# A change to a kernel

A Trainium2 kernel in Tile. Each change is traced through the code before it is run; then its result is given, and at the end why.

## The inputs

From the reference program:

~~~python
D_MODEL = 1024
BATCH = 1
SEQ = 256
DEPTH = 2
GRID_W = 64
CTX_LEN = 256
N_BRANCH = 3
MIX_W = 512
SHORT_CONV = 4
DN_H = 4
DN_DK = 128
DN_DV = MIX_W // DN_H
DN_W = DN_H * DN_DK
DN_CHUNK = 64
LRU_W = MIX_W
LRU_G = 8
LRU_BS = LRU_W // LRU_G
LRU_C = 8.0
DA_H = 4
DA_D = 64
DA_DV = MIX_W // DA_H
DA_QW = DA_H * 2 * DA_D
ATTN_BLOCK = 128
ROPE_BASE = 10000.0
ROPE_NF = DA_D // 4
D_FF = -(-8 * D_MODEL // (3 * 256)) * 256
SPLIT = (DN_W, DN_W, DN_H * DN_DV, DN_H * DN_DV, 2 * DN_H, 2 * DN_H, LRU_W, LRU_W, DA_QW, DA_QW, DA_H * DA_DV, N_BRANCH * D_MODEL)
IN_COLS = sum(SPLIT)
kernel_name = 'hybrid_gdn_rglru_diffattn_prefix_dit'
_first_inputs = setup_inputs
_narrow_inputs = setup_inputs
~~~

The reference program's inputs, by name, type and shape:

~~~text
x: float32 [1, 256, 1024]
c: float32 [1, 1024]
ctx: float32 [1, 256, 1024]
c_ctx: float32 [1024]
w_mod: float32 [2, 1024, 6144]
b_mod: float32 [2, 6144]
norm_mix: float32 [2, 1024]
norm_ffn: float32 [2, 1024]
w_in: float32 [2, 1024, 7696]
dn_conv: float32 [2, 4, 1536]
dn_a_log: float32 [2, 2, 4]
dn_dt_bias: float32 [2, 2, 4]
dn_norm: float32 [2, 128]
lru_conv_w: float32 [2, 4, 512]
lru_conv_b: float32 [2, 512]
lru_wa: float32 [2, 2, 8, 64, 64]
lru_ba: float32 [2, 2, 512]
lru_wi: float32 [2, 2, 8, 64, 64]
lru_bi: float32 [2, 2, 512]
lru_lambda: float32 [2, 2, 512]
da_lambda: float32 [2, 4, 64]
da_norm: float32 [2, 128]
w_branch: float32 [2, 3, 512, 1024]
w_out: float32 [2, 1024, 1024]
w_ffn_gate: float32 [2, 1024, 2816]
w_ffn_up: float32 [2, 1024, 2816]
w_ffn_down: float32 [2, 2816, 1024]
norm_final: float32 [1024]
~~~

## The kernel

This version passes the check below. Parts that the changes do not touch are left out, as marked.

~~~python
import math
from contextlib import ExitStack
import numpy as np
import concourse.bass as bass
import concourse.tile as tile
from concourse import mybir
F32 = mybir.dt.float32
F32R = mybir.dt.float32r
F16 = mybir.dt.float16
AF = mybir.ActivationFunctionType
ALU = mybir.AluOpType
AX = mybir.AxisListType
PSUM = bass.MemoryType.PSUM
DRAM = bass.MemoryType.DRAM
L = 2
# ... lines 16 to 18 left out
EARLY = 6
NFIRST = 5
MB = 6
MW = 256
D = 1024
# ... lines 24 to 27 left out
LEVELS = (1, 2, 4, 8, 16, 32)
CTX, LAT, ALL = slice(0, 256), slice(256, 512), slice(0, 512)
_V = {}
_n = 0
for _name, _w in (("nm", 8), ("nf", 8), ("bm", 48), ("dcw", 48), ("lcw", 16), ("lcb", 4), ("lba", 8), ("lbi", 8),
# ... lines 33 to 35 left out
NVL = _n
_C = {"nfin": 2 * NVL, "sgn": 2 * NVL + 8, "eps6": 2 * NVL + 9, "eps5": 2 * NVL + 10, "lnh": 2 * NVL + 11,
      "lnq": 2 * NVL + 12, "one": 2 * NVL + 13, "tiny": 2 * NVL + 14, "sel": 2 * NVL + 15}
NV = 2 * NVL + 17
NF32 = 768
NK = NF32 + 2 * len(LEVELS) * 64
def _consts():
    c = np.zeros((128, NK), np.float32)
    i = np.arange(128)
    J, II = i[:, None], i[None, :]
    c[:, 0:128] = np.eye(128)
    c[:, 128:256] = 1.0
    inv = (np.float32(10000.0) ** (-np.arange(16, dtype=np.float32) / np.float32(16))).astype(np.float32)
    t = np.arange(256)
    pos = np.stack([t // 64, t % 64], 0).astype(np.float32)
    p = i % 64
    ang = (pos[p // 32] * inv[p % 16][:, None]).astype(np.float32)
    c[:, 256:512] = np.cos(ang)
    c[:, 512:768] = np.sin(ang) * np.where((p % 32) < 16, -1.0, 1.0)[:, None]
    for d in range(2):
        for n, b in enumerate(LEVELS):
            lo, hi = (J, II) if d == 0 else (II, J)
            m = -(((lo // (2 * b)) == (hi // (2 * b))) & ((lo // b) % 2 == 0) & ((hi // b) % 2 == 1)).astype(np.float32)
            if n == 0:
                m = m + np.eye(128, dtype=np.float32)
# ... lines 61 to 71 left out
def _layout(x, c, ctx, c_ctx, w_mod, b_mod, norm_mix, norm_ffn, w_in, dn_conv, dn_a_log, dn_dt_bias, dn_norm,
            lru_conv_w, lru_conv_b, lru_wa, lru_ba, lru_wi, lru_bi, lru_lambda, da_lambda, da_norm, w_branch, w_out,
            w_ffn_gate, w_ffn_up, w_ffn_down, norm_final):
    a = {}
    h = np.concatenate([ctx[0], x[0]], 0)
    a["hin"] = np.ascontiguousarray(h.T.reshape(8, 128, T).transpose(1, 0, 2))
    cc = np.zeros((128, 8, 32), np.float32)
# ... lines 79 to 85 stand in the diff
    for l in range(L):
        def put(name, val):
            vec[:, l * NVL + _V[name]:][:, :val.shape[1]] = val
        put("nm", fm(norm_mix[l]))
        put("nf", fm(norm_ffn[l]))
        put("bm", fm(b_mod[l]))
        put("dcw", dn_conv[l].reshape(4, 12, 128).transpose(2, 1, 0).reshape(128, 48))
        put("lcw", lru_conv_w[l].reshape(4, 4, 128).transpose(2, 1, 0).reshape(128, 16))
# ... lines 94 to 99 left out
        for d in range(2):
            vec[d * 32:d * 32 + 4, l * NVL + _V["dtb"]] = dn_dt_bias[l, d]
            vec[d * 32:d * 32 + 4, l * NVL + _V["alog"]] = dn_a_log[l, d]
    vec[:, _C["nfin"]:][:, :8] = fm(norm_final)
    vec[:64, _C["sgn"]] = 1.0
    vec[64:, _C["sgn"]] = -1.0
    vec[:, _C["eps6"]] = 1e-6
    vec[:, _C["eps5"]] = 1e-5
    vec[:, _C["lnh"]] = math.log(0.5)
    vec[:, _C["lnq"]] = math.log(0.5) - 0.5 * math.log(128.0)
    vec[:, _C["one"]] = 1.0
    vec[:, _C["tiny"]] = 1e-30
    for m in range(2):
        vec[m::32, _C["sel"] + m] = 1.0
    a["vec"] = vec
    a["cst"] = _consts()
    a["dal"] = np.ascontiguousarray(da_lambda.reshape(L, 1, 256))
    gw = np.zeros((L, 128, 2, 2, 4, 128), np.float32)
    for n, w in enumerate((lru_wa, lru_wi)):
# ... lines 119 to 121 left out
    a["gw"] = gw.reshape(L, 128, 2048)
    w = np.zeros((L, NW, 128, 8, 128), np.float32)
    def cols(m):
        n = m.shape[1] // 128
        return m.reshape(-1, 128, n, 128).transpose(2, 1, 0, 3)
    for l in range(L):
        wi = w_in[l]
        ab = np.zeros((D, 128), np.float32)
# ... lines 130 to 133 left out
        for at, c0, n in ((W_K, 512, 4), (W_Q, 0, 4), (W_V, 1024, 4), (W_LX, 2064, 4), (W_DQ, 3088, 4), (W_DK, 3600, 4),
                          (W_DV, 4112, 4), (W_Z, 1536, 4), (W_LY, 2576, 4), (W_G, 4624, 24)):
            w[l, at:at + n] = cols(wi[:, c0:c0 + n * 128])
        br = w_branch[l].reshape(3, 4, 128, 4, 2, 128)
        w[l, W_BR:W_BR + 12] = br.transpose(3, 0, 2, 4, 1, 5).reshape(12, 128, 8, 128)
# ... lines 139 to 141 left out
        dn = np.zeros((8, 128, 24, 128), np.float32)
        dn[:, :, :NF] = cols(w_ffn_down[l])
        w[l, W_DN:W_DN + 24] = dn.reshape(8, 128, 3, 8, 128).transpose(0, 2, 1, 3, 4).reshape(24, 128, 8, 128)
    a["w"] = w.reshape(L, NW, 128, 1024)
    return a
def build(tc, I, out, dbg=None):
    nc = tc.nc
    V, S, G, PE, SP = nc.vector, nc.scalar, nc.gpsimd, nc.tensor, nc.sync
    es = ExitStack()
    def pool(name, bufs=1, **k):
        return es.enter_context(tc.tile_pool(name=name, bufs=bufs, **k))
    cp = pool("cp")
# ... lines 154 to 157 left out
    dp = pool("dp", 1, space=DRAM)
    uid = [0]
    def nm(s):
        uid[0] += 1
        return f"{s}_{uid[0]}"
# ... lines 163 to 171 left out
    def bank(tag="dn", dt=F32):
        return banks["pool"].tile([128, 512], dt, tag=tag, name=nm(tag), bufs=banks["n"][tag])
# ... lines 174 to 181 left out
    psum(mm=2, pg=2, dn=3, md=1)
    cst = cp.tile([128, NF32], F32, name="cst")
    vec = cp.tile([128, NV], F32, name="vec")
    s_act = cp.tile([128, 8, 32], F32, name="s_act")
    ident = cst[:, 0:128]
    ones = cst[:, 128:256]
    cos, sin = cst[:, 256:512], cst[:, 512:768]
    nlv = len(LEVELS)
    id16 = cp.tile([128, 128], F16, name="id16")
    neg16 = cp.tile([128, 128], F16, name="neg16")
    idh = cp.tile([128, 64], F16, name="idh")
    def vc(l, name, j=0, n=1):
        o = l * NVL + _V[name] + j
        return vec[:, o:o + n]
    def cc(name, n=1):
        return vec[:, _C[name]:_C[name] + n]
    sel = cc("sel", 2)
    HALVES = (slice(0, 64), slice(64, 128))
    how = {"hi": [S], "lo": [V]}
    def slab(l, n, a=0, b=8, early=300):
        k = slice(a, b)
# ... lines 203 to 205 left out
        with tc.high_priority(offset=early) if early else ExitStack():
            SP.dma_start(r32[:, k], I["w"][l, n].rearrange("p (k c) -> p k c", k=8)[:, k])
        with tc.high_priority(offset=400):
            eh, el = [e.pop(0) for e in how.values()]
            (eh.copy if eh is S else eh.tensor_copy)(hi[:, k], r32[:, k])
# ... lines 211 to 214 left out
    def gemm(ps, w, ks, xs, tk, first=True, last=True):
        hi, lo = w
        n = len(ks)
        for i, k in enumerate(ks):
            xh, xl = xs[i]
            PE.matmul(ps, lhsT=hi[:, k], rhs=xh[:, tk], start=first and i == 0, stop=False)
            PE.matmul(ps, lhsT=hi[:, k], rhs=xl[:, tk], start=False, stop=False)
            PE.matmul(ps, lhsT=lo[:, k], rhs=xh[:, tk], start=False, stop=last and i == n - 1)
    def split(y, hi, lo, eng=None):
        S.copy(hi, y)
        (eng or G).tensor_tensor(lo, in0=y, in1=hi.bitcast(F32), op=ALU.subtract)
        return hi, lo
# ... lines 227 to 302 stand in the diff
    class Norm:
        def __init__(self, p, sq="nsq", rs="nrs", nsq=2, nrs=2):
            self.p, self.sq, self.rs, self.nsq, self.nrs = p, sq, rs, nsq, nrs
            self.acc = p.tile([128, 512], F32, tag="nacc", name=nm("nacc"), bufs=1)
            tc.keep_in_program_order(S.preload_act_table_set("sqrt_and_others"))
        def add(self, k, hk, tk):
            if k == 0:
                S.activation(self.acc[:, tk], hk[:, tk], AF.Square)
# ... lines 311 to 313 left out
            V.tensor_tensor(self.acc[:, tk], in0=self.acc[:, tk], in1=sq[:, tk], op=ALU.add)
        def root(self, tk):
            n = (tk.stop - tk.start) // 128
            ps = bank()
            for c in range(n):
                o = tk.start + c * 128
                PE.matmul(ps[:, c:c + 1], lhsT=self.acc[:, o:o + 128], rhs=ones[:, 0:1], start=True, stop=True)
            r = rp.tile([128, 4], F32, tag="r", name=nm("r"), bufs=2)[:, :n]
            S.activation(r, ps[:, :n], AF.Sqrt, scale=1.0 / D, bias=cc("eps6"))
            V.reciprocal(r, r)
            return r
        def close(self, tk):
            r = self.root(tk)
            n = r.shape[1]
            dg = self.p.tile([128, 512], F32, tag=self.rs, name=nm("dg"), bufs=self.nrs)
            V.tensor_tensor(dg.rearrange("p (c t) -> p c t", t=128)[:, :n], in0=ident.unsqueeze(1).to_broadcast([128, n, 128]),
                            in1=r.unsqueeze(2).to_broadcast([128, n, 128]), op=ALU.mult)
            ps = bank()
            PE.matmul(ps[:, tk], lhsT=ones, rhs=dg[:, :128 * n], start=True, stop=True)
            rs = self.p.tile([128, 512], F32, tag=self.rs, name=nm("nrs"), bufs=self.nrs)
            S.copy(rs[:, tk], ps[:, tk])
            return rs, ps
    def new_u():
        return [[up.tile([128, 512], F32R, tag=t, name=nm(t)) for t in ("uh", "ul")] for _ in range(8)]
    def modulate(u, h, rs, l, which, tk, p, tag="nt", bufs=4, ks=range(8)):
        for k in ks:
            t = p.tile([128, 512], F32, tag=tag, name=nm("nt"), bufs=bufs)
            hi, lo = u[k]
            for sl, i in ((CTX, 1), (LAT, 0)):
                if tk in (ALL, sl):
                    a = amod[l][which][:, k, i:i + 1]
                    b = modT[l][:, which * 24 + k, i:i + 1]
# ... lines 346 to 350 left out
                    else:
                        G.tensor_tensor(t[:, sl], in0=h[k][:, sl], in1=rs[:, sl], op=ALU.mult)
                        V.tensor_scalar(t[:, sl], in0=t[:, sl], scalar1=a, scalar2=b, op0=ALU.mult, op1=ALU.add)
                        S.copy(hi[:, sl], t[:, sl])
                        G.tensor_tensor(lo[:, sl], in0=t[:, sl], in1=hi.bitcast(F32)[:, sl], op=ALU.subtract)
    def by_halves(work, h, nn, l, which, tks, p, first, tag="nt", bufs=4):
        u = new_u()
        for tk in tks:
            work(tk)
            rs, _ = nn.close(tk)
            modulate(u, h, rs, l, which, tk, p, tag, bufs)
        ws = [(bank(b), slab(l, n)) for n, b in first]
# ... lines 363 to 365 left out
        return u, {n: w[0] for (n, _), w in zip(first, ws)}
    FIRST = ((W_AB, "mm"), (W_K, "pg"))
    hd = dp.tile([128, 8, 512], F32, name="hd")
    lvd = dp.tile([128, 2 * len(LEVELS) * 64], F16, name="lvd")
    def new_h():
        t = [hp.tile([128, 4, 512], F32, tag="h", name=nm("h")) for _ in range(2)]
        return [t[k // 4][:, k % 4] for k in range(8)]
    sp, done_sp = scope("st")
    s_in = sp.tile([128, 8, 32], F32, name="s_in")
    h = new_h()
    nn = Norm(sp)
    u = new_u()
    first = ("mm", "mm", "pg", "pg", "md", "dn")[:NFIRST]
    nfst = len(first)
    pre = {n: bank(b) for n, b in enumerate(first)}
    for k in range(8):
        SP.dma_start(h[k], I["hin"][:, k])
        nn.add(k, h[k], ALL)
    SP.dma_start(cst[:, 0:256], I["cst"][:, 0:256])
    SP.dma_start(s_in, I["cc"])
    SP.dma_start(vec, I["vec"])
# ... lines 387 to 400 stand in the diff
        return w32
    w32 = quarter(0)
    for i in range(4):
        whi, wlo = [sp.tile([128, nfst, 2, 128], F32R, tag=t, name=nm(t), bufs=2) for t in ("whi", "wlo")]
        for n in range(nfst):
            S.copy(whi[:, n], w32[:, n])
# ... lines 407 to 409 left out
        for n, ps in pre.items():
            gemm(ps, (whi[:, n], wlo[:, n]), range(2), u[2 * i:2 * i + 2], ALL, first=i == 0, last=i == 3)
    SP.dma_start(cst[:, 256:NF32], I["cst"][:, 256:NF32])
    done_sp()
    for l in range(L):
        full = l == 0
        W = 512 if full else 256
        TK = slice(512 - W, 512)
        O = slice(0, W)
# ... lines 419 to 422 left out
        oacc = mp.tile([128, 4, W], F32, name=nm("oacc"))
        fp, done_fp = scope("fil")
        xq, done_x = scope("cv")
        def f4(w=512, dtype=F32):
            return fp.tile([128, 4, 512], dtype, tag="f4", name=nm("f"), bufs=3)[:, :, :w]
# ... lines 428 to 430 left out
        def proj(n, tk, tag=None):
# ... lines 432 to 436 left out
            ps = bank(tag)
# ... lines 438 to 440 left out
        def rstd4(x, w, scale, bias, lnc, p):
            sq = p.tile([128, 4, 512], F32, tag="r4", name=nm("sq"), bufs=1)[:, :, :w]
            S.activation(sq, x, AF.Square)
            ps = bank()
            with tc.high_priority(offset=60):
                for j in range(4):
                    PE.matmul(ps[32 * j:32 * j + 32, :w], lhsT=ones[:, 0:32], rhs=sq[:, j], start=True, stop=True,
                              tile_position=(0, 32 * j))
            ps = ps[:, :w]
            rs = p.tile([128, 512], F32, tag="rs", name=nm("rs"), bufs=1)[:, :w]
            S.activation(rs, ps, AF.Ln, scale=scale, bias=bias)
            S.activation(rs, rs, AF.Exp, scale=-0.5, **({} if lnc is None else {"bias": lnc}))
            rd = dp.tile([4, 512], F32, tag="rd", name=nm("rd"), bufs=2)
            SP.dma_start(rd[:, :w], rs[0:128:32])
            r4 = p.tile([128, 4, 512], F32, tag="r4", name=nm("r4"), bufs=1)[:, :, :w]
            SP.dma_start(r4, rd[:, :w].partition_broadcast(128))
            return r4
        sm = cp.tile([128, 32], F32, tag="sm", name=nm("sm"), bufs=2)
        nal, sp4, dnw, daw = sm[:, 0:1], sm[:, 1:9], sm[:, 9:10], sm[:, 10:11]
        hba, hbi = sm[:, 11:19], sm[:, 19:27]
        V.tensor_scalar(dnw, in0=vc(l, "dnn"), scalar1=0.5, scalar2=None, op0=ALU.mult)
        V.tensor_scalar(daw, in0=vc(l, "dan"), scalar1=1.0 - lam0, scalar2=None, op0=ALU.mult)
        V.tensor_scalar(hba, in0=vc(l, "lba", 0, 8), scalar1=0.5, scalar2=None, op0=ALU.mult)
        V.tensor_scalar(hbi, in0=vc(l, "lbi", 0, 8), scalar1=0.5, scalar2=None, op0=ALU.mult)
# ... lines 465 to 475 left out
        dn, done_dn = scope("dn")
        pa, done_pa = scope("pa")
        WT = 520
        def tt(tag, w=512):
            return pa.tile([128, WT], F32, tag=tag, name=nm(tag), bufs={"ta": 2, "tb": 3, "tc": 2}[tag])[:, :w]
        def dt(tag, bufs, dtype=F32):
            return dn.tile([128, 4, 128], dtype, tag=tag, name=nm(tag), bufs=bufs)
        def conv(ps, w, bias, y):
            n = ps.shape[1] // 256
# ... lines 485 to 489 left out
            S.copy(xp[:, :, 1:257], pv)
# ... lines 491 to 499 left out
        spa = tt("tc", WT)
        spx = spa[:, :512]
        V.tensor_scalar(spx, in0=ab, scalar1=cc("sgn"), scalar2=vc(l, "dtb"), op0=ALU.mult, op1=ALU.add)
# ... lines 503 to 514 left out
        def l2(s, w, lnc):
            r4 = rstd4(s, w, 0.25, cc("eps6"), lnc, pa)
            for j in range(4):
                V.tensor_tensor(s[:, j], in0=s[:, j], in1=r4[:, j], op=ALU.mult)
# ... lines 519 to 522 left out
        V.tensor_scalar(spa[:, 512:], in0=vc(l, "lam", 0, 8), scalar1=-1.0, scalar2=None, op0=ALU.mult)
        S.activation(nal, vc(l, "alog"), AF.Exp)
        V.tensor_scalar(nal, in0=nal, scalar1=-1.0, scalar2=None, op0=ALU.mult)
        gr = tt("tc", WT)
        softplus(spa, [tt("ta", WT), tt("tb", WT), tt("tb", WT), gr])
        V.tensor_scalar(sp4, in0=spa[:, 512:], scalar1=-4.0, scalar2=None, op0=ALU.mult)
        gr = gr[:, :512]
        V.tensor_scalar(spx, in0=spx, scalar1=nal, scalar2=None, op0=ALU.mult)
        S.copy(gr, spx)
        rmask = tt("tb")
# ... lines 533 to 538 left out
        gd = dp.tile([8, 512], F32, tag="gd", name=nm("gd"), bufs=2)
        S.dma_start(gd[0:4], gr[0:4])
        S.dma_start(gd[4:8], gr[32:36])
        bcol = dn.tile([128, 4, 2, 4], F32, name=nm("bcol"))
        ecol = dn.tile([128, 4, 2, 4], F32, name=nm("ecol"))
        def columns():
            pt = v4(bank())
            for c in range(4):
                PE.transpose(pt[:, c], gr[:, c * 128:(c + 1) * 128], ident)
            colt = v4(tt("tb"))
            S.copy(colt, pt)
# ... lines 550 to 554 left out
        lv = dn.tile([128, 2, nlv, 64], F16, name=nm("lv"))
        lvv = lv.rearrange("p d n c -> p (d n c)")
        if l == 0:
            for o in range(0, 2 * nlv * 64, 384):
                t = tt("tb", 384)
                SP.dma_start(t, I["cst"][:, NF32 + o:NF32 + o + 384])
                S.copy(lvv[:, o:o + 384], t)
            SP.dma_start(lvd, lvv)
        else:
            SP.dma_start(lvv, lvd)
        later.append(lambda: l2(kn, 512, cc("lnh")))
        for j in range(4):
            qkv(W_Q + j, j, TK, qn, j)
        later.append(lambda: l2(qn, W, cc("lnq")))
        sv = pa.tile([128, 4, 512], F32, name=nm("sv"))
        vt = dn.tile([128, 4, 4, 128], F32, name=nm("vtok"))
        vtok = [vt[:, c] for c in range(4)]
        def to_tokens(j):
            pt = v4(bank())
            for c in range(4):
                PE.transpose(pt[:, c], sv[:, j, c * 128:(c + 1) * 128], ident)
            S.activation(vt[:, :, j], pt, AF.Copy, scale=0.5)
        gg = [[{}, {}] for _ in range(4)]
        def spans(c):
            return slice(c * 128, (c + 1) * 128), slice(c * 128 - TK.start, (c + 1) * 128 - TK.start)
        def decay(c, d, rg, er):
            g = gg[c][d]
            end = 127 if d == 0 else 0
            S.dma_start(rg, gd[4 * d:4 * d + 4, spans(c)[0]].partition_broadcast(128))
            sc = dn.tile([128, 4, 2], F32, tag="sc", name=nm("sc"), bufs=8)
# ... lines 585 to 597 left out
        lx, dq, dk = f4(), f4(), f4()
# ... lines 599 to 606 left out
        slots = []
        if not full:
            spare = mp.tile([128, 4, W], F32, name=nm("spare"))
            slots = [t[:, j] for t in (dq[:, :, W:], spare) for j in range(4)][:EARLY]
        dq = dq[:, :, O]
        for j in range(2):
            p = proj(W_LX + j, ALL)
            flush(1 - j)
            conv(p, vc(l, "lcw", 4 * j, 4), vc(l, "lcb", j), lx[:, j])
# ... lines 616 to 618 left out
        for j in range(4):
            tap(f"qn{l}", qn[:, j])
        rot[:] = ["mm"]
        done_pa()
        pa, done_pa = scope("pc")
# ... lines 624 to 629 stand in the diff
            tk, tq = spans(c)
            need_o = full or c >= 2
            for d in range(2):
                g = gg[c][d]
                if c > 0:
                    decay(c, d, v4(tt("ta")), v4(tt("tb")))
                    yield
# ... lines 637 to 639 left out
                if c > 0:
                    between(c, d, v4(tt("tc")))
                yield
            pk = v4(bank("pg"))
            for j in range(4):
                PE.matmul(pk[:, j], lhsT=kn[:, j, tk], rhs=kn[:, j, tk], start=True, stop=True)
            cb = pa.tile([128, 2, 4, 128], F32, tag="c0", name=nm("c0"), bufs=1)
            gg[c][0]["cb"] = cb
            for d in range(2):
# ... lines 649 to 653 left out
                yield
            if need_o:
                pq = v4(bank("pg"))
                for j in range(4):
                    PE.matmul(pq[:, j], lhsT=kn[:, j, tk], rhs=qn[:, j, tq], start=True, stop=True)
# ... lines 659 to 662 left out
                yield
            pt = v4(bank("pg"))
            for j in range(4):
                PE.transpose(pt[:, j], kn[:, j, tk], ident)
            for d in range(2):
                if (d, c) not in LAST:
                    g = gg[c][d]
                    g["ko"] = ct("ko", NG)
                    for j in range(4):
                        S.activation(g["ko"][:, j], pt[:, j], AF.Copy, scale=g["sc"][:, j, 1:2])
            yield
        def mm4(lhs, rhs):
            p = v4(bank())
            for j in range(4):
                PE.matmul(p[:, j], lhsT=lhs[:, j], rhs=rhs[:, j], start=True, stop=True)
            return p
        def turn(y):
            p = v4(bank("dn", F16))
            for j in range(4):
                PE.transpose(p[:, j], y[:, j], id16)
            return p
        def mmh(p, lhs, rhs, ds=(0, 1)):
            for d in ds:
                for j in range(4):
                    for n, r in enumerate(HALVES):
                        PE.matmul(p[r, d, j], lhsT=lhs[r, d, j], rhs=rhs[r, d, j], start=True, stop=True,
                                  tile_position=(64 * n, 64 * n))
        def both():
            return bank().rearrange("p (d j c) -> p d j c", d=2, j=4)
        def ch(tag, bufs=1, n=2):
            return pa.tile([128, n, 4, 64], F16, tag=tag, name=nm(tag), bufs=bufs)
        idj = idh.unsqueeze(1).to_broadcast([128, 8, 64])
        def m8(t):
            return t.rearrange("p d j c -> p (d j) c")
        yf = pa.tile([128, 2, 4, 128], F16, name=nm("yf"))
        for d in range(2):
            G.memset(yf[HALVES[1 - d], d, :, HALVES[d]], 0.0)
        def invert(c):
            cb = gg[c][0]["cb"]
            cd = ch("cd")
            for n, r in enumerate(HALVES):
                (V.tensor_copy, S.copy)[n](cd[r], cb[r, :, :, r])
            m = pa.tile([128, 2, nlv, 4, 64], F16, tag="am", name=nm("am"), bufs=1)
            for d in range(2):
                V.tensor_tensor(m[:, d], in0=cd[:, d:d + 1].to_broadcast([128, nlv, 4, 64]),
                                in1=lv[:, d].unsqueeze(2).to_broadcast([128, nlv, 4, 64]), op=ALU.mult)
            y = m[:, :, 0]
            yield
            p = both()
            for d in range(2):
                for j in range(4):
                    for n, r in enumerate(HALVES):
                        PE.matmul(p[r, d, j], lhsT=y[r, d, j], rhs=idh[r], start=True, stop=True,
                                  tile_position=(64 * n, 64 * n))
            x = ch("x16", 2)
            S.copy(x, p)
            co = ch("co", 1, 1)[:, 0]
            for d in range(2):
                S.copy(co[HALVES[d]], cb[HALVES[d], d, :, HALVES[1 - d]])
            yield
            for n in range(1, nlv):
# ... lines 724 to 727 left out
                yield
                if n < nlv - 1:
# ... lines 730 to 733 left out
                    S.copy(x, px)
                    S.copy(y, py)
                else:
                    px, py = both()[:, 0], both()
                    for d in range(2):
                        r = HALVES[d]
                        for j in range(4):
                            PE.matmul(px[r, j], lhsT=y[r, d, j], rhs=t1[r, d, j], start=True, stop=True,
                                      tile_position=(64 * d, 64 * d))
# ... lines 743 to 749 left out
            for d in range(2):
                A, B = HALVES[d], HALVES[1 - d]
# ... lines 752 to 757 left out
            for d in range(2):
                A, B = HALVES[d], HALVES[1 - d]
                for j in range(4):
                    PE.matmul(p[A, j], lhsT=t1[B, j], rhs=yf[B, d, j, B], start=True, stop=True,
                              tile_position=(B.start, A.start))
# ... lines 763 to 765 left out
            parts = [[v4(m[:, d, o:o + 2].rearrange("p n j c -> p (n j c)")) for o in (0, 2, 4)] for d in range(2)]
            x0 = []
            for d in range(2):
                x0.append(ct("x32", NI))
                S.copy(x0[d], turn(yf[:, d]))
            yield
            for d in range(2):
                r, rl, z = parts[d]
                p = v4(bank())
                for j in range(4):
                    PE.matmul(p[:, j], lhsT=cb[:, d, j], rhs=x0[d][:, j], start=True, stop=False)
                    PE.matmul(p[:, j], lhsT=neg16, rhs=id16, start=False, stop=True)
                S.activation(r, p, AF.Copy, scale=-256.0)
                V.scalar_tensor_tensor(rl, in0=p, scalar=-256.0, in1=r, op0=ALU.mult, op1=ALU.subtract)
            yield
            for d in range(2):
                r, rl, z = parts[d]
                S.activation(z, mm4(r, yf[:, d]), AF.Copy, scale=1.0 / 256)
            yield
            for d in range(2):
                r, rl, z = parts[d]
                p = v4(bank())
                for j in range(4):
                    for i, (f, t) in enumerate(((r, yf[:, d]), (rl, yf[:, d]), (r, z))):
                        PE.matmul(p[:, j], lhsT=f[:, j], rhs=t[:, j], start=i == 0, stop=i == 2)
# ... lines 791 to 793 left out
            yield
        st = [None, None]
        done = set()
        def scan(d, *cs):
            for c in cs:
# ... lines 799 to 803 left out
                else:
                    r = v4(tt("ta"))
# ... lines 806 to 809 left out
                    yield
                w = v4(tt("tb"))
                S.copy(w, mm4(g["y"], r))
                yield
                if (d, c) not in LAST:
                    pn = mm4(g["ko"], w)
                if full or c >= 2:
                    po = v4(bank())
                    for j in range(4):
                        PE.matmul(po[:, j], lhsT=w[:, j], rhs=g["qk"][:, j], start=True, stop=s is None)
                        if s is not None:
                            PE.matmul(po[:, j], lhsT=s[:, j], rhs=g["qs"][:, j], start=False, stop=True)
                if (d, c) not in LAST:
                    if s is None:
                        st[d] = s = ct(f"s{d}", 1)
                        S.copy(s, pn)
# ... lines 826 to 829 left out
                yield
                if full or c >= 2:
                    if c in done:
                        V.tensor_tensor(oacc[:, :, tq], in0=po, in1=oacc[:, :, tq], op=ALU.add)
                    else:
                        S.copy(oacc[:, :, tq], po)
                        done.add(c)
                yield
# ... lines 838 to 853 left out
        def rope(ps, t):
            w = ps.shape[1]
            if w == 512:
                S.copy(t[:, CTX], ps[:, CTX])
            ps, t = ps[:, w - 256:], t[:, w - 256:]
            r1, r2 = [xq.tile([128, 256], F32, tag=f"ro{i}", name=nm("ro")) for i in range(2)]
            S.copy(r1, ps)
# ... lines 861 to 865 left out
        for j in range(2, 4):
            conv(proj(W_LX + j, ALL), vc(l, "lcw", 4 * j, 4), vc(l, "lcb", j), lx[:, j])
            tap(f"lx{l}", lx[:, j])
        for at, t4, tk in ((W_DQ, dq, TK), (W_DK, dk, ALL)):
            for j in range(4):
                rope(proj(at + j, tk), t4[:, j])
                tap(f"dqk{l}", t4[:, j])
        early = {}
# ... lines 874 to 881 stand in the diff
        done_x()
        gp, done_g = scope("g", "right")
        def gates(m):
            res = []
            for n in range(3):
                if (m, n) in early:
                    res.append(early[m, n])
                    continue
                res.append(gate(m, n, gp.tile([128, W], F32, tag="gt", name=nm("gt"), bufs=10 if full else 24 - EARLY)))
            return res
        cq, done_c = scope("c")
        def ct(tag, bufs, w=512):
            return cq.tile([128, w], F32, tag=tag, name=nm(tag), bufs=bufs)
        r4 = rstd4(oacc, W, 1.0 / 128, cc("eps6"), None, cq)
        V.scalar_tensor_tensor(oacc, in0=oacc, scalar=dnw, in1=r4, op0=ALU.mult, op1=ALU.mult)
        how.update(hi=[V], lo=[V])
        rot[:] = ["mm"]
        hs = gp.tile([128, 4, 512], F32, name=nm("hs"))
        def lru(d):
            gw = cq.tile([128, 2, 4, 128], F32, tag="gw", name=nm("gw"), bufs=1)
            SP.dma_start(gw, I["gw"][l].rearrange("p (n d j c) -> p n d j c", n=2, d=2, j=4)[:, :, d])
            a, b = [hp.tile([128, 4, 512], F32, tag="h", name=nm("lab")) for _ in range(2)]
            for j in range(4):
                e = d * 4 + j
                p = pair()
                for t, n, hb in ((a, 0, hba), (b, 1, hbi)):
                    PE.matmul(p[:, n], lhsT=gw[:, n, j], rhs=lx[:, j], start=True, stop=True)
# ... lines 909 to 913 left out
            q = cq.tile([128, 4, 512], F32, tag="r4", name=nm("lq"), bufs=1)
            V.tensor_tensor(q, in0=a, in1=a, op=ALU.mult)
            V.tensor_scalar(q, in0=q, scalar1=-1.0, scalar2=1.0, op0=ALU.mult, op1=ALU.add)
            S.activation(q, q, AF.Ln, bias=cc("tiny"))
            S.activation(q, q, AF.Exp, scale=0.5, bias=cc("lnh"))
            V.tensor_tensor(b, in0=b, in1=q, op=ALU.mult)
            for j in range(4):
                if d == 0:
                    V.tensor_tensor_scan(hs[:, j], data0=a[:, j], data1=b[:, j], initial=0.0, op0=ALU.mult, op1=ALU.add)
                    continue
                ho = ct("ho", 1)
                V.tensor_tensor_scan(ho[:, 255::-1], data0=a[:, j, 255::-1], data1=b[:, j, 255::-1], initial=0.0,
                                     op0=ALU.mult, op1=ALU.add)
# ... lines 927 to 940 stand in the diff
        ls = ct("ls", 1, 4)
        dv4 = da.rearrange("p (a b c) -> p a b c", a=2, b=2)
        V.tensor_tensor(lm.rearrange("p (a c) -> p a c", a=2), in0=dv4[:, :, 0], in1=dv4[:, :, 1], op=ALU.mult)
        V.tensor_reduce(ls[:, 0:2], in_=lm.rearrange("p (a c) -> p a c", a=2), op=ALU.add, axis=AX.X)
        S.activation(ls[:, 0:2], ls[:, 0:2], AF.Exp)
        V.tensor_tensor(ls[:, 2:3], in0=ls[:, 1:2], in1=ls[:, 0:1], op=ALU.subtract)
        nlam = ls[:, 3:4]
        V.tensor_scalar(nlam, in0=ls[:, 2:3], scalar1=-lam0, scalar2=None, op0=ALU.add)
        dvt = []
        for j in range(4):
            t = ct("dv", 1)
            S.copy(t, proj(W_DV + j, ALL))
            pt = v4(bank())
            for c in range(4):
                PE.transpose(pt[:, c], t[:, c * 128:(c + 1) * 128], ident)
            t = v4(ct("dvt", 4))
            S.copy(t, pt)
            dvt.append(t)
        scale = 64 ** -0.5
        def unit(j, qt, o):
            nk = 2 if qt < 2 else 4
            keys = slice(0, nk * 128)
            tq = slice(qt * 128 - TK.start, (qt + 1) * 128 - TK.start)
            s12 = pair()
            mx = cq.tile([128, 2], F32, tag="mx", name=nm("mx"), bufs=3)
            sm2 = cq.tile([128, 4], F32, tag="sm2", name=nm("sm2"), bufs=3)
            with tc.high_priority(offset=60):
                for i in range(2):
                    r = slice(64 * i, 64 * i + 64)
                    PE.matmul(s12[:, i, keys], lhsT=dq[r, j, tq], rhs=dk[r, j, keys], start=True, stop=True,
                              tile_position=(64 * i, 0))
            V.tensor_reduce(mx, in_=s12[:, :, keys], op=ALU.max, axis=AX.X)
            V.tensor_scalar(mx, in0=mx, scalar1=-scale, scalar2=None, op0=ALU.mult)
            pe = []
            for i in range(2):
                e = ct(f"pe{i}", 2)
                S.activation(e[:, keys], s12[:, i, keys], AF.Exp, scale=scale, bias=mx[:, i:i + 1],
                             accum_out=sm2[:, i:i + 1])
# ... lines 979 to 984 left out
            pt = v4(bank())
            for b in range(nk):
                PE.transpose(pt[:, b], pe[0][:, b * 128:(b + 1) * 128], ident)
            t = v4(ct("pT", 2))
            S.copy(t[:, :nk], pt[:, :nk])
            po = bank()
            for b in range(nk):
                PE.matmul(po[:, 0:128], lhsT=dvt[j][:, b], rhs=t[:, b], start=b == 0, stop=b == nk - 1)
            V.tensor_copy(o[:, tq], po[:, 0:128])
        o4 = cq.tile([128, 4, W], F32, name=nm("o4"))
# ... lines 995 to 1001 stand in the diff
            tap(f"yc{l}", o4[:, j])
        yh, yl = (f4(W, F32R), f4(W, F32R)) if full else v2(f4(512, F32R))
        split(o4, yh, yl)
        yc = [(yh[:, j], yl[:, j]) for j in range(4)]
        ahead = 3 if full else 8
        gt = {m: gates(m) for m in range(ahead)}
        done_c()
        psum(mm=2, pg=2, dn=3, md=1)
# ... lines 1010 to 1017 stand in the diff
        for j in range(4):
            ps = proj(W_Z + j, TK)
            zs = ct("zs", 1)[:, O]
            S.activation(zs, ps, AF.Tanh, scale=0.5)
            V.scalar_tensor_tensor(zs, in0=zs, scalar=1.0, in1=ps, op0=ALU.add, op1=ALU.mult)
            V.tensor_tensor(zs, in0=zs, in1=oacc[:, j], op=ALU.mult)
            tap(f"ya{l}", zs)
            ya.append(split(zs, *[cq.tile([128, 512], F32R, tag="ya", name=nm("ya"), bufs=8)[:, O] for _ in range(2)]))
        yh, yl = [hp.tile([128, 4, 512], F32R, tag="h", name=nm("yb")) for _ in range(2)]
        for j in range(4):
            ps = proj(W_LY + j, TK)
            ge = ct("zs", 1)[:, O]
            S.activation(ge, ps, AF.Gelu_apprx_tanh)
# ... lines 1031 to 1037 stand in the diff
            for n, y in enumerate((ya, yb, yc)):
                w = slab(l, W_BR + 3 * q + n)
                for i in range(2):
                    m = 2 * q + i
                    ps = bank(("mm", "dn")[i])[:, O]
                    gemm(ps, w, range(4 * i, 4 * i + 4), y, O)
                    t = ct("macc", 2)[:, O] if n == 0 else ct("zs", 1)[:, O]
                    V.scalar_tensor_tensor(t, in0=gt[m][n], scalar=1.0, in1=ps, op0=ALU.add, op1=ALU.mult)
                    if n == 0:
# ... lines 1047 to 1053 stand in the diff
                gt[m] = gates(m)
        def residual(ps, k, g, old, t, tk=TK):
            for sl, i in ((CTX, 1), (LAT, 0)):
                if tk in (ALL, sl):
                    V.scalar_tensor_tensor(t[:, sl], in0=ps[:, sl], scalar=gmod[l][g][:, k, i:i + 1], in1=old[:, sl],
                                           op0=ALU.mult, op1=ALU.add)
        h = new_h()
        nn = Norm(cq, sq="zs", rs="macc", nsq=1, nrs=2)
        def mix_out(m, tk):
            w = slab(l, W_OUT + m)
            old = cq.tile([128, 512], F32, tag="old", name=nm("old"), bufs=2)
            SP.dma_start(old[:, tk], (I["hin"] if l == 0 else hd)[:, m, tk])
            ps = bank(("mm", "dn")[m % 2])
            gemm(ps[:, tk], w, range(8), mg, slice(tk.start - TK.start, tk.stop - TK.start))
            residual(ps, m, 0, old, h[m], tk)
            nn.add(m, h[m], tk)
        tks = (CTX, LAT) if full else (LAT,)
        late = 3 if full else 0
# ... lines 1072 to 1078 left out
        u, pre = by_halves(last, h, nn, l, 1, tks, cq, ((W_FF, "mm"), (W_FF + 1, "dn")), "ya", 8)
        for m in range(8):
            tap(f"hm{l}", h[m])
        how["lo"] = [V]
        done_c()
        done_g()
        done_fp()
        done_mp()
# ... lines 1087 to 1095 stand in the diff
                proj(W_FF + 2 * f + i, TK, ("mm", "dn")[i]) for i in range(2)]
            t = fp.tile([128, W], F32, tag="ft", name=nm("ft"), bufs=3)
            S.activation(t, pg, AF.Tanh, scale=0.5)
            V.scalar_tensor_tensor(t, in0=t, scalar=1.0, in1=pg, op0=ALU.add, op1=ALU.mult)
            V.tensor_tensor(t, in0=t, in1=pu, op=ALU.mult)
            hid.append(split(t, *[fp.tile([128, W], F32R, tag="hid", name=nm("hid"), bufs=2 * NF) for _ in range(2)]))
            take(mods, 4)
        nn = Norm(fp)
        def ffn_out(m, tk):
            ps = bank(("mm", "dn")[m % 2])
            for i, n in enumerate((8, 8, NF - 16)):
                gemm(ps[:, tk], slab(l, W_DN + 3 * m + i, 0, n), range(n), hid[8 * i:8 * i + n],
                     slice(tk.start - TK.start, tk.stop - TK.start), i == 0, i == 2)
            residual(ps, m, 1, h[m], h[m], tk)
            nn.add(m, h[m], tk)
            if l == 0 and tk != CTX:
                SP.dma_start(hd[:, m, LAT], h[m][:, LAT])
        late = 2 if full else 0
# ... lines 1114 to 1120 stand in the diff
            for m in range(8 - late, 8):
                ffn_out(m, tk)
        if l == 0:
            u, pre = by_halves(last, h, nn, 1, 0, tks, fp, FIRST)
        else:
            rs, ps = nn.close(LAT)
            for k in YO:
                if k in YG:
                    G.tensor_tensor(y[:, k], in0=y[:, k], in1=rs[:, LAT], op=ALU.mult)
                else:
                    V.scalar_tensor_tensor(y[:, k], in0=h[k][:, LAT], scalar=cc("nfin", 8)[:, k:k + 1], in1=ps[:, LAT],
                                           op0=ALU.mult, op1=ALU.mult)
                (S if k in YG else SP).dma_start(out[:, k], y[:, k])
        for m in range(8):
            tap(f"hf{l}", h[m])
# ... lines 1136 to 1142 stand in the diff
    import concourse.bacc as _bacc
    from concourse.bass_utils import run_bass_kernel_spmd as _run
    a = _layout(**{k: np.asarray(v) for k, v in inputs.items()})
    nc = _bacc.Bacc("TRN2", target_bir_lowering=False, num_devices=1)
    aps = {n: nc.dram_tensor(f"in_{n}", s, F32, kind="ExternalInput").ap() for n, s in _INS}
# ... lines 1148 to 1150 left out
    r = _run(nc, [{f"in_{n}": np.ascontiguousarray(a[n]) for n, _ in _INS}], core_ids=[0])
    y = np.asarray(r.results[0]["out"])
    return np.ascontiguousarray(y.transpose(2, 1, 0).reshape(1, 256, D))
~~~

## The check

Each version is built for the chip and then run in the instruction-level simulator with its race detector on. The run must end, and the outputs must be finite and agree with the reference within bounds. A version can fail by a data race, a semaphore race, a deadlock, NaN or inf, wrong values, a read of memory that it has not written, or a refusal by the build. The simulator fills memory that was never written with NaN and refuses most reads of bytes that still belong to an earlier tile. Tile gives a tile its slot at its first write; tiles of one tag take their slots in the order in which the code first writes them, while other ready work may be reordered; a deadlock over slots is found when the kernel is built. The race detector takes semaphore waits and drains, with what follows from them, as order. Queue order serves between TensorE's matmuls and transposes, except in the row-tile case below; on another engine it does not order a compute instruction's write after an earlier compute instruction's read, whatever the distance. It also counts as data races, when nothing orders them, two engines on one PSUM bank and 32-partition quadrant, reads included; two matmuls from different row tiles of one tiling mode into one bank and quadrant; and two Pool instructions in which different Q7 cores both read or both write the same 16 partitions, the cores being counted from each operand's start partition. A wait on an engine's compute instruction covers its earlier compute instructions. Most reads of SBUF or PSUM bytes last written under another tensor's name are refused, padding included.

## Change 1, to the kernel above

~~~diff
--- before.py
+++ after.py
@@ -79,7 +79,8 @@
     cc[:, :, 0] = c[0].reshape(8, 128).T
     cc[:, :, 1] = c_ctx.reshape(8, 128).T
     a["cc"] = cc
-    a["wmod"] = w_mod
+    a["wmod"] = np.ascontiguousarray(w_mod[0, :, :2 * D])
+    a["wmt"] = np.ascontiguousarray(w_mod.transpose(0, 2, 1)).reshape(L, 48, 128, D)
     def fm(v):
         return v.reshape(-1, 128).T
     vec = np.zeros((128, NV), np.float32)
@@ -227,76 +228,65 @@
     modT = [cp.tile([128, 48, 2], F32, name=f"modT{l}") for l in range(L)]
     amod = [[cp.tile([128, 8, 2], F32, name=f"am{l}{j}") for j in range(2)] for l in range(L)]
     gmod = [[cp.tile([128, 8, 2], F32, name=f"gm{l}{j}") for j in range(2)] for l in range(L)]
-    def mod_out(l, q, src, nv):
-        nb = MW // 128
-        o = modT[l][:, q * nb:(q + 1) * nb, 0:nv]
-        V.tensor_tensor(o, in0=src, in1=vc(l, "bm", q * nb, nb).unsqueeze(2).to_broadcast([128, nb, nv]), op=ALU.add)
-        c, k = q * nb // 8, slice(q * nb % 8, q * nb % 8 + nb)
+    def mod_out(l, k0, nb, nv):
+        o = modT[l][:, k0:k0 + nb, 0:nv]
+        V.tensor_tensor(o, in0=o, in1=vc(l, "bm", k0, nb).unsqueeze(2).to_broadcast([128, nb, nv]), op=ALU.add)
+        c, k = k0 // 8, slice(k0 % 8, k0 % 8 + nb)
         i = c // 3
         if c % 3 == 1:
             V.scalar_tensor_tensor(amod[l][i][:, k, 0:nv], in0=o, scalar=1.0, op0=ALU.add, op1=ALU.mult,
                                    in1=vc(l, ("nm", "nf")[i], k.start, nb).unsqueeze(2).to_broadcast([128, nb, nv]))
         if c % 3 == 2:
             V.tensor_scalar(gmod[l][i][:, k, 0:nv], in0=o, scalar1=0.5, scalar2=None, op0=ALU.mult)
-    def mod_turn(ps, ev, tag):
-        S.copy(ev, ps)
-        pt = bank(tag)[:, :MW].rearrange("p (b f) -> p b f", f=128)
-        for b in range(MW // 128):
-            PE.transpose(pt[:, b], ev[:, b * 128:(b + 1) * 128], ident)
-        return pt.rearrange("p b (g r) -> p b r g", r=32)
-    def mod_unit(l, q, tag, p, bufs):
+    def mod_unit(q, tag, p, bufs):
+        nb = MW // 128
         wm = p.tile([128, 8, MW], F32, tag="wm", name=nm("wm"), bufs=bufs)
-        SP.dma_start(wm, I["wmod"][l, :, q * MW:(q + 1) * MW].rearrange("(a p) c -> p a c", p=128))
+        SP.dma_start(wm, I["wmod"][:, q * MW:(q + 1) * MW].rearrange("(a p) c -> p a c", p=128))
         ps = bank(tag)[:, :MW]
         with tc.high_priority(offset=60):
             for k in range(8):
                 j = 32 * (k % 4)
                 PE.matmul(ps[j:j + 32], lhsT=s_act[:, k], rhs=wm[:, k], start=k < 4, stop=k >= 4, tile_position=(0, j))
-        pt = mod_turn(ps, p.tile([128, MW], F32, tag="mev", name=nm("mev"), bufs=1), tag)
-        r = p.tile([128, MW // 128, 2], F32, tag="mr", name=nm("mr"), bufs=2)
-        V.tensor_reduce(r, in_=pt[:, :, 0:2], op=ALU.add, axis=AX.X)
-        mod_out(l, q, r, 2)
-    def mod_steps(groups, tag, accs, wm):
-        n = wm[0].shape[1]
-        parts = [(l, q, nv, k) for g in groups for l, q, nv in g for k in range(0, 8, n)]
+        ev = p.tile([128, MW], F32, tag="mev", name=nm("mev"), bufs=1)
+        S.copy(ev, ps)
+        pt = bank(tag)[:, :MW].rearrange("p (b f) -> p b f", f=128)
+        for b in range(nb):
+            PE.transpose(pt[:, b], ev[:, b * 128:(b + 1) * 128], ident)
+        V.tensor_reduce(modT[0][:, q * nb:(q + 1) * nb], in_=pt.rearrange("p b (g r) -> p b r g", r=32)[:, :, 0:2], op=ALU.add,
+                        axis=AX.X)
+        mod_out(0, q * nb, nb, 2)
+    sd = dp.tile([2, D], F32, name="sd")
+    def mod_steps(chunks, junk, sb, wm):
+        nh = sb.shape[1]
+        parts = []
+        for hs in (range(2),) if nh == 2 else ((0,), (1,)):
+            parts += [(l, c, nv, f, h) for l, c, nv in chunks for f in range(8) for h in hs]
+        def vectors(h):
+            SP.dma_start(sb[:, 0 if nh == 1 else h], sd[:, h * 512:(h + 1) * 512].partition_broadcast(128))
         def load(i):
             if i < len(parts):
-                l, q, _, k = parts[i]
-                SP.dma_start(wm[i % len(wm)], I["wmod"][l, k * 128:(k + n) * 128, q * MW:(q + 1) * MW].rearrange(
-                    "(a p) c -> p a c", p=128))
+                l, c, _, f, h = parts[i]
+                SP.dma_start(wm[i % len(wm)], I["wmt"][l, c * 8 + f, :, h * 512:(h + 1) * 512])
+        for h in range(nh):
+            vectors(h)
         for i in range(len(wm)):
             load(i)
-        i = 0
-        for a, g in enumerate(groups):
-            acc = accs[a % len(accs)]
-            at = 0
-            for l, q, nv in g:
-                for k0 in range(0, 8, n):
-                    for k in range(k0, k0 + n):
-                        for v in range(nv):
-                            x, t, c = wm[i % len(wm)][:, k - k0], acc[:, at + v], s_act[:, k, v:v + 1]
-                            if k == 0:
-                                V.tensor_scalar(t, in0=x, scalar1=c, scalar2=None, op0=ALU.mult)
-                            else:
-                                V.scalar_tensor_tensor(t, in0=x, scalar=c, in1=t, op0=ALU.mult, op1=ALU.add)
-                    load(i + len(wm))
-                    i += 1
-                    yield
-                at += nv
-            ps = bank(tag)[:, :MW]
-            with tc.high_priority(offset=60):
-                for j in range(4):
-                    PE.matmul(ps[32 * j:32 * j + 32], lhsT=ones[:, 0:32], rhs=acc[:, j], start=True, stop=True,
-                              tile_position=(0, 32 * j))
-            pt = mod_turn(ps, acc[:, 0], tag)
-            at = 0
-            for l, q, nv in g:
-                mod_out(l, q, pt[:, :, 0, at:at + nv], nv)
-                at += nv
+        for i, (l, c, nv, f, h) in enumerate(parts):
+            if nh == 1 and h == 1 and parts[i - 1][4] == 0:
+                vectors(1)
+            k = c * 8 + f
+            if h == 1 and f == 0:
+                more = cp.tile([128, 8, 2], F32, tag="more", name=nm("more"), bufs=2)
+            for v in range(nv):
+                o = modT[l][:, k, v:v + 1] if h == 0 else more[:, f, v:v + 1]
+                V.scalar_tensor_tensor(junk, in0=wm[i % len(wm)], scalar=1.0, in1=sb[:, 0 if nh == 1 else h, v], op0=ALU.mult,
+                                       op1=ALU.mult, accum_out=o)
+            load(i + len(wm))
+            if h == 1 and f == 7:
+                o = modT[l][:, c * 8:c * 8 + 8, 0:nv]
+                V.tensor_tensor(o, in0=o, in1=more[:, :, 0:nv], op=ALU.add)
+                mod_out(l, c * 8, 8, nv)
             yield
-    MODS = [[(0, q, 2), (0, q + 1, 2)] for q in range(8, 24, 2)]
-    MODS += [[(1, q, 2), (1, q + 1, 2)] for q in range(0, 8, 2)]
-    MODS += [[(1, q + i, 1) for i in range(4)] for q in range(8, 24, 4)]
     def take(gen, n=1):
         for _ in range(n):
             next(gen, None)
@@ -387,14 +377,16 @@
     S.activation(s_act, s_in, AF.Tanh, scale=0.5)
     V.scalar_tensor_tensor(s_act, in0=s_act, scalar=1.0, in1=s_in, op0=ALU.add, op1=ALU.mult)
     V.tensor_scalar(s_act, in0=s_act, scalar1=0.5, scalar2=None, op0=ALU.mult)
+    for v in range(2):
+        S.dma_start(sd[v].rearrange("(k p) -> p k", p=128), s_act[:, :, v])
     V.tensor_copy(id16, ident)
     V.tensor_scalar(neg16, in0=ident, scalar1=-1.0, scalar2=None, op0=ALU.mult)
     for r in HALVES:
         V.tensor_copy(idh[r], ident[r, r])
     rs, _ = nn.close(ALL)
     def quarter(i):
-        mod_unit(0, i, "dn", sp, MB)
-        mod_unit(0, 4 + i, "dn", sp, MB)
+        mod_unit(i, "dn", sp, MB)
+        mod_unit(4 + i, "dn", sp, MB)
         w32 = sp.tile([128, nfst, 2, 128], F32, tag="w32", name=nm("w32"), bufs=2)
         SP.dma_start(w32, I["w"][0, 0:nfst].rearrange("n p (k c) -> p n k c", k=8)[:, :, 2 * i:2 * i + 2])
         modulate(u, h, rs, 0, 0, ALL, sp, bufs=8, ks=range(2 * i, 2 * i + 2))
@@ -624,6 +616,8 @@
         psum(mm=2, pg=1, dn=5)
         LAST = ((0, 3), (1, 2))
         NG, NI = 4, 2
+        def tt(tag, w=512):
+            return pa.tile([128, 512], F32, tag=tag, name=nm(tag), bufs={"ta": 2, "tb": 3, "tc": 2}[tag])[:, :w]
         def ct(tag, bufs, dtype=F32):
             return pa.tile([128, 4, 128], dtype, tag=tag, name=nm(tag), bufs=bufs)
         def prep(c):
@@ -874,8 +868,6 @@
         def gate(m, n, t):
             S.activation(t, proj(W_G + n * 8 + m, TK), AF.Tanh, scale=0.5)
             return t
-        for i, t in enumerate(slots):
-            early[divmod(i, 3)] = gate(*divmod(i, 3), t)
         psum(mm=2, pp=2, dn=2)
         done_pa()
         done_dn()
@@ -927,14 +919,10 @@
                 V.tensor_tensor_scan(ho[:, :255:-1], data0=a[:, j, :255:-1], data1=b[:, j, :255:-1],
                                      initial=ho[:, 0:1], op0=ALU.mult, op1=ALU.add)
                 V.tensor_tensor(hs[:, j, TK], in0=hs[:, j, TK], in1=ho[:, TK], op=ALU.add)
-        mods = iter(())
-        if full:
-            t = [cq.tile([128, 4, MW], F32, tag=t, name=nm(t), bufs=b) for t, b in (("mac", 1), ("mwm", 2), ("mwm", 2))]
-            mods = mod_steps(MODS[:3], "dn", t[:1], t[1:])
         lru(0)
-        take(mods)
         lru(1)
-        take(mods)
+        for i, t in enumerate(slots):
+            early[divmod(i, 3)] = gate(*divmod(i, 3), t)
         da = ct("da", 1, 256)
         S.dma_start(da, I["dal"][l].partition_broadcast(128))
         lm = ct("lm", 1, 128)
@@ -995,7 +983,6 @@
         for j in range(4):
             for qt in ((0, 1, 2, 3) if full else (2, 3)):
                 unit(j, qt, o4[:, j])
-                take(mods)
         r4 = rstd4(o4, W, 1.0 / 128, cc("eps5"), None, cq)
         V.scalar_tensor_tensor(o4, in0=o4, scalar=daw, in1=r4, op0=ALU.mult, op1=ALU.mult)
         for j in range(4):
@@ -1010,8 +997,9 @@
         cq, done_c = scope("m")
         mods = iter(())
         if full:
-            t = f4().rearrange("p a c -> p (a c)").rearrange("p (a c) -> p a c", c=MW)
-            mods = mod_steps(MODS[3:6], "md", [t[:, 0:4]], [t[:, 4:6], t[:, 6:8]])
+            t = f4().rearrange("p a c -> p (a c)")
+            mods = mod_steps([(0, c, 2) for c in (2, 3, 4)], bank("md"), t[:, 0:1024].rearrange("p (h v c) -> p h v c", h=1, v=2),
+                             [t[:, o:o + 512] for o in (1024, 1536)])
         how.update(hi=[S], lo=[V])
         rot[:] = ["mm", "dn", "pg"]
         ya, yb = [], []
@@ -1031,7 +1019,7 @@
             V.tensor_tensor(ge, in0=hs[:, j, TK], in1=ge, op=ALU.mult)
             tap(f"yb{l}", ge)
             yb.append(split(ge, yh[:, j, O], yl[:, j, O]))
-            take(mods)
+            take(mods, 3)
         mg = []
         for q in range(4):
             acc = [None, None]
@@ -1047,7 +1035,7 @@
                         acc[i] = t
                     else:
                         V.tensor_tensor(acc[i], in0=acc[i], in1=t, op=ALU.add)
-                take(mods, 2)
+                take(mods, 3)
             for i in range(2):
                 mg.append(split(acc[i], *[cq.tile([128, W], F32R, tag="mg", name=nm("mg"), bufs=16) for _ in range(2)]))
             for m in range(len(gt), min(8, 2 * q + 2 + ahead)):
@@ -1087,9 +1075,9 @@
         fp, done_f = scope("f")
         mods = iter(())
         if full:
-            mods = mod_steps(MODS[6:], "md", [fp.tile([128, 4, MW], F32, tag="mac", name=nm("mac"), bufs=2) for _ in range(2)],
-                             [fp.tile([128, 512], F32, tag="nt", name=nm("mwm"), bufs=4).rearrange("p (a c) -> p a c", c=MW)
-                              for _ in range(4)])
+            mods = mod_steps([(0, 5, 2), (1, 0, 2), (1, 1, 2)] + [(1, c, 1) for c in range(2, 6)], bank("md"),
+                             fp.tile([128, 2, 2, 512], F32, name=nm("sb")),
+                             [fp.tile([128, 512], F32, tag="nt", name=nm("mwm"), bufs=4) for _ in range(4)])
         hid = []
         for f in range(NF):
             pg, pu = [ps[:, TK] for ps in pre.values()] if f == 0 else [
@@ -1114,7 +1102,7 @@
         y = None if full else fp.tile([128, 8, 256], F32, name="y")
         for m in range(8 - late):
             ffn_out(m, TK)
-            take(mods, 6)
+            take(mods, 4)
             if not full and m in YG:
                 V.tensor_scalar(y[:, m], in0=h[m][:, LAT], scalar1=cc("nfin", 8)[:, m:m + 1], scalar2=None, op0=ALU.mult)
         def last(tk):
@@ -1136,7 +1124,7 @@
         done_f()
     banks["exit"]()
     es.close()
-_INS = [("hin", (128, 8, 512)), ("cc", (128, 8, 32)), ("wmod", (L, D, 6 * D)), ("vec", (128, NV)), ("cst", (128, NK)),
+_INS = [("hin", (128, 8, 512)), ("cc", (128, 8, 32)), ("wmod", (D, 2 * D)), ("wmt", (L, 48, 128, D)), ("vec", (128, NV)), ("cst", (128, NK)),
         ("dal", (L, 1, 256)), ("gw", (L, 128, 2048)), ("w", (L, NW, 128, 1024))]
 _OUT = (128, 8, 256)
 def kernel(**inputs):
~~~

### Trace

1. The diff, hunk by hunk.
- H1: `wmod` becomes `w_mod[0, :, :2*D]`; new input `wmt`, shape (L, 48, 128, D).
- H2: `mod_out` adds the bias in place on `modT`; `mod_unit` reduces into `modT[0]`; new DRAM tile `sd` [2, 1024]; `mod_steps` becomes VectorE dot products with `accum_out`, a PSUM `junk`, broadcast vectors `sb`, and `cp` tag `more` (bufs 2).
- H3: two DMAs from the ScalarE queue, `s_act[:, :, v]` to `sd[v]`.
- H4: `mod_unit` loses the layer argument.
- H5: `tt` in scope "pc" shrinks from 520 to 512 columns.
- H6, H7: early gates move behind `lru(1)`; the `mods` of scope "c" (tags `mac`, `mwm`) go.
- H8: `take(mods)` leaves the attention loop.
- H9 to H11: scope "m" runs chunks (0,2), (0,3), (0,4), bank `md` as junk, one `f4` tile cut into `sb` and two `wm`; takes of 3.
- H12, H13: scope "f" runs seven chunks, new tile `sb`, four `nt` tiles; take 6 becomes 4.
- H14: `_INS` updated.

2. `mod_unit`. `quarter(i)` calls q = i and 4+i, nb = 2. q = 0 writes `modT[0][:, 0:2]`, q = 7 writes rows 14:16; the largest column is 8·256 = 2048, the width of the new `wmod`. The reduce input is [128, 2, 2, 4] over g, the output [128, 2, 2]. `mod_out(0, 2q, 2, 2)`: q = 4 gives k0 = 8, c = 1, k = 0:2, and writes `amod[0][0]`. This is what `modulate(..., ks=range(2*i, 2*i+2))` reads. The reduce writes each row before the in-place add reads it.

3. Layout of `wmt` and `sd`. `wmt[l, k, p, :]` is column k·128+p of `w_mod[l]`, over the 1024 features. `sd[v][k*128+p] = s_act[p, k, v]`, and `cc[p, k, v]` is feature k·128+p. So `sb[:, h, v]` holds features h·512 to h·512+511, the same slice as `wmt[..., h*512:(h+1)*512]`. The sum on partition p is `modT[l][p, k, v]` before bias, h = 0 part plus `more`. The indices agree. All 2×1024 elements of `sd` are written at the start, before any `vectors`.

4. The H3 DMA. The source `s_act[:, :, v]` has last-dimension step 32 elements, count 8. The destination `sd[v].rearrange("(k p) -> p k", p=128)` has step 1 on p and step 128 on its last dimension k. Neither side has a contiguous run longer than one 4-byte element. Is that operand legal? The Trainium skill, page "DMA: Bandwidth & Descriptors", states that a strided last dimension lowers to one descriptor per element and advises against it. That is 1024 descriptors over 16 engines, 64 each, far below the 65,535 limit of the same page. Partitions come from dim 0 only, and each destination element is named once. The hardware rules permit it. In the printed passing code every DMA has a contiguous last dimension (`rs[0:128:32]` strides partitions only), so this form is new to the kernel. Whether the builder guards against it, the Trainium skill does not say. The question stays open as a build risk.

5. Step count in scope "m". nh = 1 gives 3·8 parts with h = 0, then 24 with h = 1: 48 yields. Printed takes: 4·3 = 12 in the `W_LY` loop and 4·3·3 = 36 in the branch loop, 48 in all. The 48th `next` runs part 47, including `mod_out(0, 32, 8, 2)`, and stops at its yield. Before the change the need was 3·(8+1) = 27 against 4 + 24 = 28, which confirms that the branch take sits inside the n loop. `gmod[0][0]` is finished at part 31, `amod[0][1]` at part 47; both come before `mix_out` and `by_halves` in program order.

6. Step count in scope "f". nh = 2 gives 7·8·2 = 112 parts. D_FF = 2816, NF = 22, so 22·4 = 88. With late = 2 the loop gives 6·4 = 24, total 112. The count is exact; the old need was 14·9 = 126 with groups of 2·4+1 = 9 (five groups) and 4·4+1 = 17 (four groups), correctly 45 + 68 = 113 against 88 + 36 = 124. Chunk (0,5) ends at part 15, ahead of the first `residual(ps, m, 1, ...)`. Chunks (1,0), (1,1) end at part 47, with nv = 2 for the ALL modulate. Chunks (1,2..5) write only v = 0, and layer 1 reads i = 0 only since tk = LAT.

7. `more` and buffer reuse. With nh = 2 the order is (f0,h0), (f0,h1), …; `more` is allocated at (f0,h1), just before its first write, and read at (f7,h1), after all eight rows are written. With nv = 1 only `more[:, :, 0:1]` is written and read. `load(i + len(wm))` rewrites `wm[i % len(wm)]` after the reads of part i in program order, on one tile, so Tile places the wait. `vectors(1)` at part 24 rewrites `sb` after the h = 0 readers in the same way. At i = 0 the test `h == 1` is false.

8. `junk` in PSUM. The write is fp32 [128, 512], one full bank, both tensor inputs in SBUF from partition 0. The Trainium skill, page "PSUM — Partial Sum Buffer", allows VectorE 4-byte writes there. Only VectorE touches the bank; successive writes to one tile are tracked by Tile. `md` has one slot; in scope "m" `rot` is mm, dn, pg and the first tile's last write is part 47, before the scope "f" tile is first written. The bank is never read. Layer 1 takes no `md` bank in the printed lines.

9. Four `nt` tiles in scope "f". They fill all 4 slots until part 111. `by_halves(..., fp, FIRST)` takes `nt` tiles only after the last take, so the slots free; the structure equals the earlier one.

10. Moved gates, layer 1. `slots` has 6 entries: four from the upper half of the `dq` tile, two from `spare` in `mp`. Both tiles outlive `done_x`. Each slot is written by `gate` before `gates(m)` returns it, which happens after the attention. The `dq` slot of tag `f4` was already held by these entries; layer 1 takes one `f4` for `yh, yl`. `proj` now uses rot ["mm"], present in `psum(mm=2, pp=2, dn=2)`. No cycle appears.

11. Space. Scope "c" loses 12 KiB per partition. Scope "f" swaps `mac` (2×4 KiB) for `sb` (8 KiB). `more` adds 128 bytes. "pc" shrinks; its printed uses need 512 columns. Lines 1072 to 1078 and 1114 to 1120 are partly left out.

12. Weighing. Indices, counts, first writes and slots all close in steps 2, 3 and 5 to 11. The accumulating `scalar_tensor_tensor` with a PSUM output is new but within the stated rules. The riskiest new access is the H3 DMA into `sd`, element-wise on both sides, a form the passing code never uses and the first new instruction that a build check meets. The printed lines show it in bounds and complete: the `rearrange("(k p) -> p k", p=128)` matches the layout of `cc`, and Tile orders `vectors` behind it. No printed line shows a refusal, a race or an unwritten read. The forecast is a pass, with a build refusal of that DMA as the main alternative.

Verdict before the run: it passes the check (chance of passing: 57 in 100).

### Result

The version passed the check. It also gave the right result on a Trainium2 chip.

## Why change 1 passed

A near version read memory that it had not written, or went out of bounds:

~~~text
RuntimeError: Attempt to read data for sbuf tensor o4_636_4004 (id: 431) accessed memory that's potentially conflicting with
  - qk_330_1971 (line 622, 
~~~

From that version to this one:

~~~diff
--- before.py
+++ after.py
@@ -984,5 +984,5 @@
             for qt in ((0, 1, 2, 3) if full else (2, 3)):
                 unit(j, qt, o4[:, j])
-                r4 = rstd4(o4, W, 1.0 / 128, cc("eps5"), None, cq)
+        r4 = rstd4(o4, W, 1.0 / 128, cc("eps5"), None, cq)
         V.scalar_tensor_tensor(o4, in0=o4, scalar=daw, in1=r4, op0=ALU.mult, op1=ALU.mult)
         for j in range(4):
~~~

The line that the near version tests is `r4 = rstd4(o4, W, 1.0 / 128, cc("eps5"), None, cq)`, directly below the removed `take(mods)`. `o4` is a fresh tile in `cq`. Each `unit` fills one 128-column block with `V.tensor_copy(o[:, tq], po[:, 0:128])`, while `S.activation(sq, x, AF.Square)` in `rstd4` reads all of `o4`. Outside both loops, here and in the passing kernel, that read follows all 16 blocks (8 in layer 1).

The near version indents the call into the `qt` loop. After j = 0, qt = 0, one block of 16 is written. The message names the read tensor `o4_636_4004` and the earlier owner `qk_330_1971`, likely a `g["qk"]` tile of the closed scope "pc". The reader is likely that Square; the message does not name it. The deciding rule is the check's, confirmed by the message: most reads of bytes last written under another tensor's name are refused, this one included. On a chip the last call would still see a complete `o4` (not run).

The other tight place comes from the code: takes equal parts exactly, 12 + 36 = 48 in scope "m" and 88 + 24 = 112 in scope "f", so the last `mod_out` is emitted.

The trace in hindsight. Steps 3, 5, 6 and 7 decided it: layouts, exact take counts, first writes of `more`. Step 6 miscounts the old need: "14·9 = 126", then "five groups" and "45 + 68 = 113". `MODS[6:]` holds six groups of 9 and four of 17, so 54 + 68 = 122 against 124. Its "ALL modulate" for layer 1 is two calls, one for CTX and one for LAT, since `by_halves` loops over `tks`; nv = 2 is needed all the same. Step 11 calls "1114 to 1120" partly left out; the diff prints all seven lines, while 1072 to 1078 are left out whole. Step 6 infers NF = 22 from D_FF; step 10 rests on the unprinted body of `proj`. The hunk listed as H8 was never traced, and the near version broke there. The result settles step 4's doubt: the element-wise DMA into `sd` builds and runs on the chip.

To carry over. When a line is deleted from the end of a loop body, check the indentation of the statement that follows. If it reads a whole tile that the loop fills block by block, count the blocks written before its first execution.
